# A change to a kernel

A Trainium2 kernel in Tile. Each change is traced through the code before it is run; then its result is given, and at the end why.

## The inputs

From the reference program:

~~~python
D_MODEL = 1024
BATCH = 1
SEQ = 256
DEPTH = 2
HEAD_DIM = 64
MIX_WIDTH = D_MODEL
DIFF_WIDTH = MIX_WIDTH // 2
DIFF_HEADS = DIFF_WIDTH // (2 * HEAD_DIM)
SWA_WIDTH = MIX_WIDTH - DIFF_WIDTH
SWA_Q_HEADS = SWA_WIDTH // HEAD_DIM
SWA_KV_HEADS = 2
SWA_GROUP = SWA_Q_HEADS // SWA_KV_HEADS
WINDOW = 128
BLOCK = 128
D_FF = ((8 * D_MODEL // 3 + 127) // 128) * 128
ROPE_THETA = 10000.0
ALPHA = (2.0 * DEPTH) ** 0.25
BETA = (8.0 * DEPTH) ** -0.25
LN_EPS = 1e-5
RMS_EPS = 1e-5
DQ = DIFF_HEADS * 2 * HEAD_DIM
DK = DIFF_HEADS * 2 * HEAD_DIM
DV = DIFF_HEADS * 2 * HEAD_DIM
SQ = SWA_Q_HEADS * HEAD_DIM
SK = SWA_KV_HEADS * HEAD_DIM
SV = SWA_KV_HEADS * HEAD_DIM
IN_COLS = DQ + DK + DV + SQ + SK + SV
kernel_name = "hymba_diffattn_swa_macaron_deepnorm_encoder"
_drawn_inputs = setup_inputs
def setup_inputs(seed: int = 0) -> dict:
    key = jax.random.key(seed)
    ks = jax.random.split(key, 14)
    f32 = jnp.float32
    x = jax.random.normal(ks[0], (BATCH, SEQ, D_MODEL), f32)
    positions = jnp.broadcast_to(jnp.arange(SEQ, dtype=jnp.int32)[None, :], (BATCH, SEQ))
    col_scale = jnp.concatenate([
        jnp.ones((DQ + DK,), f32), jnp.full((DV,), BETA, f32),
        jnp.ones((SQ + SK,), f32), jnp.full((SV,), BETA, f32)])
    w_in = jax.random.normal(ks[1], (DEPTH, D_MODEL, IN_COLS), f32) * (D_MODEL ** -0.5) * col_scale
    w_out = jax.random.normal(ks[2], (DEPTH, MIX_WIDTH, D_MODEL), f32) * (MIX_WIDTH ** -0.5) * BETA
    diff_lambda = jax.random.normal(ks[3], (DEPTH, 4, HEAD_DIM), f32) * 0.1
    diff_subln_g = 1.0 + 0.02 * jax.random.normal(ks[4], (DEPTH, 2 * HEAD_DIM), f32)
    swa_sink = 0.5 * jax.random.normal(ks[5], (DEPTH, SWA_Q_HEADS), f32)
    ffn1_w_in = jax.random.normal(ks[6], (DEPTH, D_MODEL, 2 * D_FF), f32) * (D_MODEL ** -0.5)
    ffn1_w_out = jax.random.normal(ks[7], (DEPTH, D_FF, D_MODEL), f32) * (D_FF ** -0.5) * BETA
    ffn2_w_in = jax.random.normal(ks[8], (DEPTH, D_MODEL, 2 * D_FF), f32) * (D_MODEL ** -0.5)
    ffn2_w_out = jax.random.normal(ks[9], (DEPTH, D_FF, D_MODEL), f32) * (D_FF ** -0.5) * BETA
    ln_g = 1.0 + 0.02 * jax.random.normal(ks[10], (DEPTH, 3, D_MODEL), f32)
    ln_b = 0.02 * jax.random.normal(ks[11], (DEPTH, 3, D_MODEL), f32)
    return {"x": x, "positions": positions, "w_in": w_in, "w_out": w_out,
            "diff_lambda": diff_lambda, "diff_subln_g": diff_subln_g, "swa_sink": swa_sink,
            "ffn1_w_in": ffn1_w_in, "ffn1_w_out": ffn1_w_out,
            "ffn2_w_in": ffn2_w_in, "ffn2_w_out": ffn2_w_out,
            "ln_g": ln_g, "ln_b": ln_b}
def setup_inputs(seed=0):
    import zlib
    import numpy as np
    out = dict(_drawn_inputs(seed))
    spreads = {}
    factors = {'diff_lambda': 5.643, 'diff_subln_g': 8.0, 'swa_sink': 8.0}
    for name, (base, spread) in spreads.items():
        noise = np.random.default_rng([zlib.crc32(name.encode()), seed]).standard_normal(out[name].shape)
        drawn = base * np.exp(spread * noise) if base else spread * noise
        out[name] = __import__('jax').numpy.asarray(drawn.astype(out[name].dtype))
    for name, factor in factors.items():
        out[name] = (out[name] * factor).astype(out[name].dtype)
    return out
~~~

## The kernel

This version passes the check below.

~~~python
import math
from contextlib import ExitStack
import concourse.bass as bass
import concourse.tile as tile
from concourse import mybir
from concourse.masks import make_identity
from concourse._compat import with_exitstack
F32 = mybir.dt.float32
F32R = mybir.dt.float32r
BF16 = mybir.dt.bfloat16
I32 = mybir.dt.int32
AF = mybir.ActivationFunctionType
ALU = mybir.AluOpType
AX = mybir.AxisListType
PSUM = bass.MemoryType.PSUM
PE = mybir.EngineType.PE
ACT = mybir.EngineType.Activation
DVE = mybir.EngineType.DVE
P = 128
SEQ = 256
D = 1024
KT = D // P
DFF = 2816
JT = DFF // P
DEPTH = 2
HD = 64
ALPHA = (2.0 * DEPTH) ** 0.25
LN_EPS = 1e-5
RMS_EPS = 1e-5
SCALE = HD ** -0.5
NEG = -(2.0 ** 100)
MAGIC = 1.5 * 2.0 ** 23
TAIL = 4
SPLIT = 3
TCUT = 2
LOOK = 8
NB = 4
LATER = 100
WARM = 9
STR = (0, 1, 2, 3, 4, 5, 6, 7, 8)
MIX = 13
ORDER = """
P dq 0 2; P dk 0 1; P dq 0 1; P dk 0 2; X; P dq 0 1; P dk 0 1; P dk 1 1; P dq 1 1; P dk 1 1; P dq 1 1; P dk 1 1;
P dq 1 1; P dk 1 1; P dv 1 1; P sk 0 2; P dq 1 1; P sk 1 1; T dk 0; T dq 0; P sk 1 2; P sk 0 1; T dk 1; P sq 1
1; P sk 0 1; S d 0; S d 0; T dq 1; P sk 1 1; P dv 1 1; P sq 0 1; P dv 0 1; P dv 1 1; P sq 0 1; P dv 1 1; S d 1;
S d 1; T sk 0; P sq 0 2; A 0 0; T sk 1; P dv 0 3; A 0 1; T sq 0; V 0; S s 0; A 1 0; S s 0; A 1 1; G; P sq 1 2; Y
0; P sq 1 1; V 1; O 0 2; T sq 1; O 0 2; B 0 0; S s 1; B 0 1; Y 1; W 0 0; W 0 1; S s 1; O 1 1; O 0 1; O 1 1; O 0
3; B 1 0; B 1 1; W 1 0; W 1 1; O 1 2; Z; O 1 4
"""
class Weights:
    def __init__(self, tc, pool, tmp, srcs):
        self.tc, self.nc, self.pool, self.tmp, self.srcs = tc, tc.nc, pool, tmp, srcs
        self.made, self.late = [], None
    def _halves(self, i, raw, nm=""):
        nc = self.nc
        n = raw.shape[-1]
        tag, bufs = ("", LOOK + 1) if n == 1024 else ("f", 2)
        wh = self.pool.tile([P, n], F32R, tag="wh" + tag, name=f"wh{i}{nm}", bufs=bufs)
        wl = self.pool.tile([P, n], F32R, tag="wl" + tag, name=f"wl{i}{nm}", bufs=bufs)
        nc.scalar.copy(wh, raw)
        with self.tc.high_priority(-LATER):
            nc.vector.tensor_tensor(wl, raw, wh.bitcast(F32), ALU.subtract)
        return [tuple(w[:, c : c + 512] for w in (wh, wl)) for c in range(0, n, 512)]
    def _make_pair(self, i):
        dv = self.nc.vector
        kind = self.srcs[i][0]
        a, b = slice(0, 512), slice(512, 1024)
        if kind == "Sb":
            r0, r1, ta = (self.pool.tile([P, 1024], F32, tag="raw", name=f"raw{i}{c}", bufs=5) for c in "abt")
            for r, src in zip((r0, r1), self.srcs[i][1:]):
                self.nc.sync.dma_start(r, src)
            self.pair = r0, r1, ta
            with self.tc.high_priority(-LATER // 2):
                dv.tensor_tensor(ta[:, a], r0[:, b], r0[:, a], ALU.subtract)
                dv.tensor_tensor(ta[:, b], r0[:, b], r1[:, b], ALU.add)
            self.made.append(self._halves(i, r1, "b"))
        elif kind == "St":
            r0, r1, ta = self.pair
            t4 = self.tmp.tile([P, 512], F32, tag="tmp", name=f"t4_{i}")
            with self.tc.high_priority(-LATER // 2):
                dv.tensor_tensor(r0[:, b], r1[:, b], ta[:, a], ALU.add)
                dv.tensor_tensor(t4, r1[:, a], r0[:, b], ALU.subtract)
            self.pair = r0, t4
            self.made.append(self._halves(i, ta, "t"))
        else:
            r0, t4 = self.pair
            self.made.append(self._halves(i, r0, "a") + self._halves(i, t4, "f"))
    def _make(self, i, hold=False):
        nc = self.nc
        if isinstance(self.srcs[i][0], str) and self.srcs[i][0] != "A":
            return self._make_pair(i)
        by_dma = isinstance(self.srcs[i], tuple) and self.srcs[i][0] == "A"
        raw = self.pool.tile([P, 1024], F32, tag="raw", name=f"raw{i}", bufs=5)
        wh = self.pool.tile([P, 1024], F32R, tag="wh", name=f"wh{i}", bufs=LOOK + 1)
        wl = self.pool.tile([P, 1024], F32R, tag="wl", name=f"wl{i}", bufs=LOOK + 1)
        n = 512 if i < 3 else 1024
        src = self.srcs[i]
        if by_dma:
            nc.sync.dma_start(raw, src[1])
            nc.scalar.copy(wh, raw)
            self.late = wh, wl, src[1]
            self.made.append((wh, wl))
            if not hold:
                self.low_by_dma()
            return
        rows = src if isinstance(src, tuple) else (src,)
        for c in range(0, 1024, n):
            s = slice(c, c + n)
            for q, r in enumerate(rows):
                h = P // len(rows)
                (nc.sync if i or c else nc.scalar).dma_start(raw[q * h : (q + 1) * h, s], r[:, s])
            with self.tc.high_priority(0 if i < 3 else -LATER):
                nc.scalar.copy(wh[:, s], raw[:, s])
                nc.vector.tensor_tensor(wl[:, s], raw[:, s], wh[:, s].bitcast(F32), ALU.subtract)
        self.made.append((wh, wl))
    def upto(self, n, hold=False):
        while len(self.made) < min(n, len(self.srcs)):
            self._make(len(self.made), hold)
    def low_by_dma(self):
        if self.late:
            wh, wl, src = self.late
            self.nc.scalar.mul(wl, wh.bitcast(F32), -1.0)
            self.nc.gpsimd.dma_start(wl, src, accum_op=ALU.add)
            self.late = None
    def get(self, i, hold=False):
        self.upto(i + LOOK + 1, hold)
        return self.made[i]
@with_exitstack
def encoder_kernel(
    ctx: ExitStack,
    tc: tile.TileContext,
    x_tok: bass.AP,
    x_tr: bass.AP,
    pos: bass.AP,
    inv: bass.AP,
    f1_b: bass.AP,
    f1_in: bass.AP,
    f1_out: bass.AP,
    m_in: bass.AP,
    m_in2: bass.AP,
    m_out: bass.AP,
    f2_b: bass.AP,
    f2_in: bass.AP,
    f2_out: bass.AP,
    lam_v: bass.AP,
    sub_g: bass.AP,
    sink: bass.AP,
    ln_g: bass.AP,
    ln_b: bass.AP,
    out: bass.AP,
):
    nc = tc.nc
    ctx.enter_context(tc.manual_schedule(engines={PE}))
    cp = ctx.enter_context(tc.tile_pool(name="cp", bufs=1))
    wp = ctx.enter_context(tc.tile_pool(name="wp", bufs=1))
    gp = ctx.enter_context(tc.tile_pool(name="gp", bufs=11))
    xp = ctx.enter_context(tc.tile_pool(name="xp", bufs=5))
    tp = ctx.enter_context(tc.tile_pool(name="tp", bufs=9))
    sp = ctx.enter_context(tc.tile_pool(name="sp", bufs=4))
    ps = ctx.enter_context(tc.tile_pool(name="ps", bufs=8, space=PSUM))
    mm = nc.tensor.matmul
    dv = nc.vector
    tail = [k for k in range(JT) if k // 2 not in STR]
    assert len(tail) == TAIL and len(STR) == JT - MIX
    def ffn_rows(b, w_in, w_out):
        row = lambda k: w_out[k * P : (k + 1) * P, :]
        rows = [b[k] for k in range(KT)]
        for j in range(NB, JT):
            cols = [w_in[j - NB, s] for s in range(2)]
            if j < MIX:
                rows += cols
            else:
                q = STR[j - MIX]
                rows += [("Sb", row(2 * q), row(2 * q + 1)), ("St",), cols[0], ("Sa",), ("A", cols[1]) if j < JT - 1 else cols[1]]
        return rows + [row(k) for k in tail]
    srcs = []
    for l in range(DEPTH):
        srcs += ffn_rows(f1_b[l], f1_in[l], f1_out[l])
        for c in range(3):
            srcs += [m_in[l, c, q] for q in range(4)]
        srcs += [m_in2[l, q] for q in range(2)]
        srcs += [m_in[l, 3, q] for q in range(4)]
        srcs += [m_out[l, k * P : (k + 1) * P, :] for k in range(KT // 2)]
        srcs += [tuple(m_out[l, 512 + 256 * v + HD * n : 512 + 256 * v + HD * (n + 1), :] for v in range(2))
                 for n in range(KT // 2)]
        srcs += ffn_rows(f2_b[l], f2_in[l], f2_out[l])
    W = Weights(tc, wp, tp, srcs)
    wi = 0
    xx = cp.tile([P, KT, 2, 2, P], F32R, name="xx")
    warm = cp.tile([P, 1], F32, name="warm")
    nc.gpsimd.memset(warm, 0.0)
    nc.scalar.activation(warm, warm, AF.Silu)
    one = nc.const_aps.tensor
    wps = ps.tile([P, 512], F32, tag="b", name="wps")
    for _ in range(WARM):
        mm(wps, one(1.0, [P, P], BF16), one(1.0, [P, 512], BF16), start=True, stop=True)
    def load_xt(k0, k1):
        k = slice(k0, k1)
        xr = tp.tile([P, 2, k1 - k0, P], F32, tag="tmp", name=f"xr{k0}")
        nc.sync.dma_start(xr, x_tr[:, :, k, :])
        xv = xr.rearrange("p t k c -> p k t c")
        dv.tensor_copy(xx[:, k, 0], xv)
        dv.tensor_tensor(xx[:, k, 1], xv, xx[:, k, 0].bitcast(F32), ALU.subtract)
    for k0, k1 in ((0, 1), (1, 2), (2, 4), (4, 6), (6, 8)):
        load_xt(k0, k1)
        W.upto(k1)
    x = []
    def load_x():
        for t in range(2):
            xt = xp.tile([P, D], F32, tag="x", name=f"x_in{t}")
            nc.sync.dma_start(xt, x_tok[t * P : (t + 1) * P, :])
            x.append(xt)
    ident = cp.tile([P, P], F32, name="ident")
    make_identity(nc, ident)
    mask = cp.tile([P, 3, P], F32, name="mask")
    nc.gpsimd.memset(mask, 0.0)
    nc.gpsimd.affine_select(out=mask[:, 2, :], in_=mask[:, 2, :], compare_op=ALU.is_ge, fill=NEG,
                            base=0, pattern=[[-1, P]], channel_multiplier=1)
    nc.gpsimd.affine_select(out=mask[:, 0, :], in_=mask[:, 0, :], compare_op=ALU.is_ge, fill=NEG,
                            base=0, pattern=[[1, P]], channel_multiplier=-1)
    mask = mask.rearrange("p a b -> p (a b)")
    mhalf = cp.tile([P, 4], F32, name="mhalf")
    nc.gpsimd.memset(mhalf, -0.5)
    pos_i = cp.tile([P, 2], I32, name="pos_i")
    inv_t = cp.tile([P, 32], F32, name="inv_t")
    cos_t = cp.tile([P, 2, 2, HD], F32, name="cos_t")
    sin_t = cp.tile([P, 2, 2, HD], F32, name="sin_t")
    def rotary():
        nc.sync.dma_start(pos_i, pos)
        nc.sync.dma_start(inv_t, inv.partition_broadcast(P))
        pos_f = cp.tile([P, 2], F32, name="pos_f")
        dv.tensor_copy(pos_f, pos_i)
        rt = tp.tile([P, 7, 2, 32], F32, tag="tmp", name="rt")
        a, d2, d1, d0, n, th, r = (rt[:, i] for i in range(7))
        for t in range(2):
            dv.tensor_scalar(a[:, t, :], inv_t, pos_f[:, t : t + 1], None, ALU.mult)
        def rnd(o, i, f):
            dv.tensor_scalar(o, i, f, MAGIC, ALU.mult, ALU.add)
            dv.tensor_scalar(o, o, MAGIC, None, ALU.subtract)
        def fma(o, i, f, b):
            dv.scalar_tensor_tensor(o, i, f, b, ALU.mult, ALU.add)
        two_pi = 2.0 * math.pi
        def parts(v, e):
            hi = round(v * 2.0 ** e) / 2.0 ** e
            return hi, v - hi
        ds = ((d2, 24), (d1, 17), (d0, 10))
        rho = {}
        for d, e in ds:
            rnd(d, a, 2.0 ** -e)
            fma(a, d, -(2.0 ** e), a)
            rho[e] = _centred(e)
        fma(th, d2, rho[24], a)
        fma(th, d1, rho[17], th)
        fma(th, d0, rho[10], th)
        rnd(n, th, 1.0 / two_pi)
        pa, pb = parts(two_pi, 13)
        fma(r, n, -pa, a)
        for d, e in ds:
            fma(r, d, parts(rho[e], 13)[0], r)
        fma(r, n, -pb, r)
        for d, e in ds:
            fma(r, d, parts(rho[e], 13)[1], r)
        lim = 3.1415925
        dv.tensor_scalar(r, r, lim, -lim, ALU.min, ALU.max)
        dv.tensor_scalar(a, r, -1.0, None, ALU.mult)
        dv.tensor_tensor(a, a, r, ALU.max)
        dv.tensor_scalar(a, a, -1.0, math.pi / 2, ALU.mult, ALU.add)
        nc.scalar.activation(sin_t[:, 1, :, 32:64], r, AF.Sin)
        nc.scalar.activation(cos_t[:, 1, :, 0:32], a, AF.Sin)
        dv.tensor_copy(cos_t[:, 1, :, 32:64], cos_t[:, 1, :, 0:32])
        dv.tensor_scalar(sin_t[:, 1, :, 0:32], sin_t[:, 1, :, 32:64], -1.0, None, ALU.mult)
        for tab in (cos_t, sin_t):
            dv.tensor_scalar(tab[:, 0], tab[:, 1], SCALE, None, ALU.mult)
    def load_gb(l, n):
        gt = gp.tile([P, D], F32, tag="g", name=f"lng{l}{n}")
        nc.sync.dma_start(gt, ln_g[l, n].partition_broadcast(P))
        bt = gp.tile([P, D], F32, tag="g", name=f"lnb{l}{n}")
        nc.sync.dma_start(bt, ln_b[l, n].partition_broadcast(P))
        return gt, bt
    def to_xt(src, t, nm, hs=(0, 1), gain=None):
        with tc.high_priority():
            for h in hs:
                tr = ps.tile([P, 4, P], F32, tag="b", name=f"tr_{nm}{t}{h}")
                for i in range(4):
                    c = (4 * h + i) * P
                    nc.tensor.transpose(tr[:, i, :], src[:, c : c + P], ident)
                dh = xx[:, 4 * h : 4 * h + 4, 0, t, :]
                dl = xx[:, 4 * h : 4 * h + 4, 1, t, :]
                if gain is None:
                    nc.scalar.copy(dh, tr)
                    dv.tensor_tensor(dl, tr, dh.bitcast(F32), ALU.subtract)
                else:
                    nc.scalar.mul(dh, tr, gain)
                    dv.scalar_tensor_tensor(dl, tr, gain, dh.bitcast(F32), ALU.mult, ALU.subtract)
    def layer_norm(acc, t, c, gb, nm, last=False):
        with tc.high_priority():
            z = xp.tile([P, D], F32, tag="x", name=f"x_{nm}{t}")
            st = sp.tile([P, len(acc), 6], F32, tag="st", name=f"st_{nm}{t}")
            for i, (s, a, *_) in enumerate(acc):
                dv.scalar_tensor_tensor(z[:, s], a, c / ALPHA, x[t][:, s], ALU.mult, ALU.add)
            for i, (s, *_) in enumerate(acc):
                dv.bn_stats(st[:, i, :], z[:, s])
            mv = sp.tile([P, 2], F32, tag="mv", name=f"mv_{nm}{t}")
            dv.bn_aggr(mv, st.rearrange("p a b -> p (a b)"))
            rs = sp.tile([P, 1], F32, tag="rs", name=f"rs_{nm}{t}")
            dv.tensor_scalar(rs, mv[:, 1:2], LN_EPS / (ALPHA * ALPHA), None, ALU.add)
            nc.gpsimd.tensor_tensor(rs, rs, mhalf[:, 0:1], ALU.pow)
            for h in range(2):
                s = slice(512 * h, 512 * h + 512)
                dv.scalar_tensor_tensor(z[:, s], z[:, s], mv[:, 0:1], gb[0][:, s], ALU.subtract, ALU.mult)
            for i, (a, b) in enumerate(((0, 512), (512, 768), (768, 1024)) if last and t else ((0, 512), (512, 1024))):
                s = slice(a, b)
                dv.scalar_tensor_tensor(z[:, s], z[:, s], rs, gb[1][:, s], ALU.mult, ALU.add)
                if last:
                    (nc.scalar if i == 2 else nc.sync).dma_start(out[t * P : (t + 1) * P, s], z[:, s])
        x[t] = z
    def ffn(l, n, last=False):
        nonlocal wi
        nm = f"{l}{n}"
        gs, gvs, sm = {}, {}, {}
        def g_tile(q):
            gs[q] = gp.tile([P, 2, 2, SEQ], F32R, tag="g", name=f"g_{nm}_{q}")
        def first(ts, mid=None):
            hp = [[ps.tile([P, 512], F32, tag="b", name=f"hb_{nm}_{t}{s}") for s in range(2)] for t in ts]
            for k in range(KT):
                wh, wl = W.get(wi + k)
                parts = ((0, wh, 0), (0, wl, 1), (1, wh, 2))
                if wi + k < 3:
                    todo = [(t, hb, parts[e], s) for s in range(2) for e in (0, 2, 1) for t, hb in zip(ts, hp)]
                elif wi == 0 and k < KT - 1:
                    todo = [(t, hb, parts[e], s) for e in (0, 2, 1) for t, hb in zip(ts, hp) for s in range(2)]
                else:
                    todo = [(t, hb, p, s) for t, hb in zip(ts, hp) for p in parts for s in range(2)]
                for t, hb, (g, ww, e), s in todo:
                    mm(hb[s], xx[:, k, g, t, :], ww[:, 512 * s : 512 * s + 512],
                       start=(k == 0 and e == 0), stop=(k == KT - 1 and e == 2))
                if k == KT - 3 and mid is not None:
                    mid()
            out = []
            for t, hb in zip(ts, hp):
                sg = tp.tile([P, 512], F32, tag="tmp", name=f"sgb_{nm}_{t}")
                nc.scalar.activation(sg, hb[0], AF.Silu)
                gv = tp.tile([P, 512], F32, tag="tmp", name=f"gvb_{nm}_{t}")
                dv.tensor_tensor(gv, sg, hb[1], ALU.mult)
                out.append(gv)
            return out
        def first_t(gv, t):
            tr = ps.tile([P, 4, P], F32, tag="b", name=f"trg_{nm}{t}")
            for i in range(4):
                nc.tensor.transpose(tr[:, i, :], gv[:, i * P : (i + 1) * P], ident)
            for q in range(2):
                if not t:
                    g_tile(q)
                a = slice(t * P, (t + 1) * P)
                dh = gs[q][:, :, 0, a]
                nc.scalar.copy(dh, tr[:, 2 * q : 2 * q + 2, :])
                dv.tensor_tensor(gs[q][:, :, 1, a], tr[:, 2 * q : 2 * q + 2, :], dh.bitcast(F32), ALU.subtract)
                if q in STR:
                    if not t:
                        gvs[q] = tp.tile([P, 2, 2, P], F32, tag="tmp", name=f"gvt_{nm}_{q}")
                    nc.scalar.copy(gvs[q][:, :, t, :], tr[:, 2 * q : 2 * q + 2, :])
                    if t:
                        sums_of(q, *(gvs[q][:, i, u, :] for i in range(2) for u in range(2)))()
        def wide(h, w, flip=False):
            for k in range(KT):
                mm(h, w[0][:, k * P : (k + 1) * P], xx[:, k], start=(k == 0 and not flip),
                   stop=(k == KT - 1 and flip), skip_group_check=flip)
        def narrow(h, w, flip=False):
            for k in range(KT):
                mm(h[:, 1, :], w[1][:, k * P : (k + 1) * P], xx[:, k, 0], start=(k == 0 and flip),
                   stop=(k == KT - 1 and not flip), skip_group_check=flip)
        def gather(h, tl, s):
            nc.scalar.copy(tl[:, s], h[:, 1, :])
            dv.tensor_tensor(tl[:, s], h[:, 0, :], tl[:, s], ALU.add)
        def gated(j, tl):
            nc.scalar.activation(tl[:, 0], tl[:, 0], AF.Silu)
            gv = gvs[j] = tl[:, 1]
            dv.tensor_tensor(gv, tl[:, 0], gv, ALU.mult)
            parts_of(j, gv)()
        def parts_of(j, gv):
            q, jj = divmod(j, 2)
            if not jj:
                g_tile(q)
            n = P if q in STR and jj == 0 else SEQ
            nc.scalar.copy(gs[q][:, jj, 0, 0:n], gv[:, 0:n])
            dv.tensor_tensor(gs[q][:, jj, 1, 0:n], gv[:, 0:n], gs[q][:, jj, 0, 0:n].bitcast(F32), ALU.subtract)
            if q in STR and jj:
                return sums(q, gvs[j - 1], gv)
            return lambda: None
        def bank(j, s):
            return ps.tile([P, 2, SEQ], F32, tag="b", name=f"h{'gu'[s]}_{nm}_{j}")
        def tl_tile(j):
            return tp.tile([P, 2, SEQ], F32, tag="tmp", name=f"tl_{nm}_{j}")
        def half(j, s, tl, w):
            h = bank(j, s)
            wide(h, w)
            narrow(h, w)
            hc = tp.tile([P, 2, SEQ], F32, tag="tmp", name=f"hc_{nm}_{j}{s}")
            nc.scalar.copy(hc, h)
            dv.tensor_tensor(tl[:, s], hc[:, 0], hc[:, 1], ALU.add)
        def col(*js, flip=False):
            nonlocal wi
            ts = []
            for j in js:
                hs = [bank(j, s) for s in range(2)]
                tl = tl_tile(j)
                ws = [W.get(wi), W.get(wi + 1)]
                wi += 2
                ts.append((j, hs, tl, ws))
            one, two = (narrow, wide) if flip else (wide, narrow)
            for j, hs, tl, ws in ts:
                for s in range(2):
                    one(hs[s], ws[s], flip)
            for j, hs, tl, ws in ts:
                for s in range(2):
                    two(hs[s], ws[s], flip)
                    gather(hs[s], tl, s)
                gated(j, tl)
        def sums(q, g0, g1):
            return sums_of(q, g0[:, 0:P], g0[:, P:SEQ], g1[:, 0:P], g1[:, P:SEQ])
        def sums_of(q, a11, a21, a12, a22):
            f = tp.tile([P, 4, P], F32, tag="tmp", name=f"sf_{nm}_{q}")
            pool, tag = (xp, "x") if STR.index(q) < 3 else (gp, "g")
            s = pool.tile([P, 2, 4, P], F32R, tag=tag, name=f"s_{nm}_{q}")
            sh, sl = s[:, 0], s[:, 1]
            dv.tensor_tensor(f[:, 0], a21, a22, ALU.subtract)
            dv.tensor_tensor(f[:, 1], a11, f[:, 0], ALU.subtract)
            dv.tensor_tensor(f[:, 2], a21, a11, ALU.subtract)
            dv.tensor_tensor(f[:, 3], a12, f[:, 1], ALU.subtract)
            sm[q] = sh, sl
            def split():
                nc.scalar.copy(sh, f)
                dv.tensor_tensor(sl, f, sh.bitcast(F32), ALU.subtract)
            return split
        first_x = l == 0 and n == 0
        if first_x:
            g0, g1 = first((0, 1))
        else:
            (g0,) = first((0,), lambda: to_xt(x[1], 1, f"x{nm}"))
            (g1,) = first((1,))
        wi += KT
        if not first_x:
            first_t(g0, 0)
        col(NB)
        if first_x:
            first_t(g0, 0)
        first_t(g1, 1)
        def loads(j):
            nonlocal gb
            if first_x and j == NB + 2:
                load_x()
                rotary()
            if j == JT - 2:
                gb = load_gb(l, n)
                if n == 0:
                    load_mix(l)
        gb = None
        for j in range(NB + 1, MIX, 2):
            col(j, j + 1, flip=(j - NB) % 4 == 1)
            loads(j + 1)
        pp = {}
        def pair(i, ops):
            q = STR[i]
            sh, sl = sm[q]
            what = {2: (1, 0), 3: 3, 5: 0, 7: 2, 1: (0, 0), 6: 1, 4: (1, 1)}
            for c, (bh, bl) in ops:
                if c not in pp:
                    pp[c] = ps.tile([P, 512], F32, tag="b", name=f"pp_{nm}_{c}")
                v = what[c]
                if isinstance(v, tuple):
                    ah, al = (gs[q][:, v[0], e, v[1] * P : (v[1] + 1) * P] for e in range(2))
                else:
                    ah, al = sh[:, v], sl[:, v]
                for e, (g, ww) in enumerate(((ah, bh), (ah, bl), (al, bh))):
                    mm(pp[c], g, ww, start=(i == 0 and e == 0), stop=(c in (1, 5, 6, 7) and i == len(STR) - 1 and e == 2))
        with tc.manual_schedule(engines={ACT, DVE}):
            split = lambda: None
            W.get(wi)
            for i, j in enumerate(range(MIX, JT)):
                tl = tl_tile(j)
                w = W.made[wi : wi + 5]
                (b21, b22), (t1, t3), wg, (b11, t2, t4), wu = w
                pair(i, ((2, b21), (3, b22), (5, t1), (7, t3)))
                W.get(wi + 1, hold=True)
                half(j, 0, tl, wg)
                W.low_by_dma()
                W.get(wi + 2)
                if i:
                    split = parts_of(j - 1, gvs[j - 1])
                W.get(wi + 3)
                pair(i, ((1, b11), (6, t2), (4, t4)))
                half(j, 1, tl, wu)
                nc.scalar.activation(tl[:, 0], tl[:, 0], AF.Silu)
                gv = gvs[j] = tl[:, 1]
                dv.tensor_tensor(gv, tl[:, 0], gv, ALU.mult)
                split()
                split = lambda: None
                W.get(wi + 5)
                loads(j)
                wi += 5
            parts_of(JT - 1, gv)()
        kl = tail[-SPLIT]
        lo, hi = slice(0, 512), slice(512, 1024)
        c22 = ps.tile([P, 512], F32, tag="b", name=f"acc_{nm}_11")
        acc = [[(lo, pp[2], None, tail[-1]), (hi, pp[3], None, tail[-1])],
               [(lo, pp[4], None, tail[-1]), (hi, c22, tail[0], tail[-SPLIT - 1] if last else tail[-1])]]
        fin = acc[1]
        def step(k, w, t, todo):
            wh, wl = w
            q, kk = divmod(k, 2)
            gh = gs[q][:, kk, 0, t * P : (t + 1) * P]
            gl = gs[q][:, kk, 1, t * P : (t + 1) * P]
            for g, ww, e in ((gh, wh, 0), (gh, wl, 1), (gl, wh, 2)):
                for s, a, ka, kb in todo:
                    mm(a, g, ww[:, s], start=(k == ka and e == 0), stop=(k == kb and e == 2))
        v = tp.tile([P, 512], F32, tag="tmp", name=f"v_{nm}")
        c = 0.5 / ALPHA
        add = lambda xs, p: dv.scalar_tensor_tensor(xs, p, c, xs, ALU.mult, ALU.add)
        nc.scalar.copy(v, pp[1])
        add(x[0][:, lo], pp[1])
        dv.tensor_tensor(v, pp[6], v, ALU.add)
        u5 = tp.tile([P, 512], F32, tag="tmp", name=f"u_{nm}")
        dv.tensor_tensor(u5, pp[5], v, ALU.add)
        add(x[0][:, hi], u5)
        dv.tensor_tensor(v, pp[7], v, ALU.add)
        add(x[1][:, lo], v)
        dv.tensor_tensor(v, pp[5], v, ALU.add)
        add(x[1][:, hi], v)
        ws = []
        for k in tail:
            ws.append(W.get(wi))
            wi += 1
            step(k, ws[-1], 0, acc[0])
        layer_norm(acc[0], 0, 0.5, gb, nm, last)
        if last:
            fin = [acc[1][0]] + [(slice(o, o + 256), ps.tile([P, 256], F32, tag="b", name=f"acc_{nm}_1{o}"),
                                  kl, tail[-1]) for o in (512, 768)]
        todo = [(i, acc[1]) for i in range(TAIL - SPLIT)]
        todo += [(i, [c]) for c in fin for i in range(TAIL - SPLIT, TAIL)]
        for n_, (i, cs) in enumerate(todo):
            if n_ == len(todo) - TCUT and not last:
                to_xt(x[0], 0, f"y{nm}")
            step(tail[i], ws[i], 1, cs)
            if last and cs is acc[1] and i == TAIL - SPLIT - 1:
                s, a = acc[1][1][:2]
                dv.scalar_tensor_tensor(x[1][:, s], a, 0.5 / ALPHA, x[1][:, s], ALU.mult, ALU.add)
        layer_norm(fin, 1, 0.5, gb, nm, last)
    mixc = {}
    def load_mix(l):
        lv = sp.tile([P, 4, HD], F32, tag="lv", name=f"lv{l}", bufs=1)
        nc.sync.dma_start(lv, lam_v[l].partition_broadcast(P))
        gsb = sp.tile([P, 1], F32, tag="gsb", name=f"gsb{l}", bufs=1)
        nc.sync.dma_start(gsb, sub_g[l].rearrange("(p o) -> p o", o=1))
        snk = sp.tile([P, 8], F32, tag="snk", name=f"snk{l}", bufs=1)
        nc.sync.dma_start(snk, sink[l].partition_broadcast(P))
        mixc[l] = (lv, gsb, snk)
    def mixer(l):
        nonlocal wi
        lam_init = 0.8 - 0.6 * math.exp(-0.3 * l)
        lv, gsb, snk = mixc[l]
        lp = sp.tile([P, 2, HD], F32, tag="lp", name=f"lp{l}", bufs=1)
        lvv = lv.rearrange("p (a b) d -> p a b d", a=2)
        dv.tensor_tensor(lp, lvv[:, :, 0, :], lvv[:, :, 1, :], ALU.mult)
        ls = sp.tile([P, 2], F32, tag="ls", name=f"ls{l}", bufs=1)
        dv.tensor_reduce(ls, lp, AX.X, ALU.add)
        le = sp.tile([P, 2], F32, tag="le", name=f"le{l}", bufs=1)
        nlam = sp.tile([P, 1], F32, tag="nlam", name=f"nlam{l}", bufs=1)
        dv.tensor_scalar(gsb, gsb, 1.0 - lam_init, None, ALU.mult)
        qT = [gp.tile([P, 4, SEQ], F32R, tag="g", name=f"dqT{l}{i}") for i in range(2)]
        kT = [gp.tile([P, 4, SEQ], F32R, tag="g", name=f"dkT{l}{i}") for i in range(2)]
        sqT = [gp.tile([P, 4, SEQ], F32R, tag="g", name=f"sqT{l}{i}") for i in range(2)]
        sk2 = gp.tile([P, 2, SEQ], F32R, tag="g", name=f"skT{l}")
        skT = [sk2[:, i : i + 1, :] for i in range(2)]
        vs = sp.tile([P, 2, P], F32, tag="vs", name=f"vs{l}", bufs=1)
        vd = gp.tile([P, 2, 4 * P], F32, tag="g", name=f"vd{l}")
        def proj(w0, npc, t, nm):
            cols = 512 if npc == 4 else 256
            per = 1024 // cols
            pt = ps.tile([P, 512], F32, tag="b", name=f"pj_{l}_{nm}{t}")
            def part(k0):
                for k in (k0, k0 + 1):
                    wh, wl = W.get(w0 + k // per)
                    s = slice((k % per) * cols, (k % per) * cols + cols)
                    o = pt[:, 0:cols]
                    mm(o, xx[:, k, 0, t, :], wh[:, s], start=(k == 0), stop=False)
                    mm(o, xx[:, k, 0, t, :], wl[:, s], start=False, stop=False)
                    mm(o, xx[:, k, 1, t, :], wh[:, s], start=False, stop=(k == KT - 1))
            return pt, [lambda k=k: part(k) for k in range(0, KT, 2)]
        def rope_(pt, nh, t, nm, perm=False):
            w = nh * HD
            src = pt[:, 0:w].rearrange("p (h d) -> p h d", d=HD)
            m1 = tp.tile([P, 512], F32, tag="tmp", name=f"m1_{l}_{nm}{t}")
            m2 = tp.tile([P, 512], F32, tag="tmp", name=f"m2_{l}_{nm}{t}")
            r = tp.tile([P, 512], F32, tag="tmp", name=f"r_{l}_{nm}{t}")
            m1v = m1[:, 0:w].rearrange("p (h d) -> p h d", d=HD)
            m2v = m2[:, 0:w].rearrange("p (h d) -> p h d", d=HD)
            tab = int(nm[-1] == "k")
            c = cos_t[:, tab, t : t + 1, :].to_broadcast([P, nh, HD])
            dv.tensor_tensor(m1v, src, c, ALU.mult)
            sn = sin_t[:, tab, t : t + 1, :].to_broadcast([P, nh, HD]).rearrange("p h (x d) -> p h x d", x=2)
            dv.tensor_tensor(m2v.rearrange("p h (x d) -> p h x d", x=2),
                             src.rearrange("p h (x d) -> p h x d", x=2)[:, :, ::-1, :], sn, ALU.mult)
            if perm:
                pv = "p (kv i d) -> p kv i d"
                ro = r[:, 0:w].rearrange("p (i kv d) -> p kv i d", kv=2, d=HD)
                dv.tensor_tensor(ro, m1[:, 0:w].rearrange(pv, kv=2, d=HD), m2[:, 0:w].rearrange(pv, kv=2, d=HD), ALU.add)
            else:
                dv.tensor_tensor(r[:, 0:w], m1[:, 0:w], m2[:, 0:w], ALU.add)
            return r
        def rope(*a):
            with tc.high_priority():
                return rope_(*a)
        def transp(r, n, dst, t, nm):
            tr = ps.tile([P, 4, P], F32, tag="b", name=f"tq_{l}_{nm}{t}")
            for i in range(n):
                nc.tensor.transpose(tr[:, i, :], r[:, i * P : (i + 1) * P], ident)
            a = slice(t * P, (t + 1) * P)
            nc.scalar.copy(dst[0][:, :, a], tr[:, 0:n, :])
            dv.tensor_tensor(dst[1][:, :, a], tr[:, 0:n, :], dst[0][:, :, a].bitcast(F32), ALU.subtract)
        def qk(os, q, k, h, kh, qt):
            b = slice(qt * P, (qt + 1) * P)
            for i, (m, n) in enumerate(((0, 0), (0, 1), (1, 0))):
                for c, o in enumerate(os):
                    a = slice(64 * c, 64 * c + 64)
                    mm(o, q[m][a, h, b], k[n][a, kh, :], start=(i == 0), stop=(i == 2))
        lamd = []
        def diff_scores(qt, u):
            nm = f"{l}{qt}{u}"
            with tc.high_priority():
                sc = [ps.tile([P, 2, SEQ], F32, tag="b", name=f"sd{nm}{c}") for c in range(2)]
                for i in range(2):
                    qk([s[:, i, :] for s in sc], qT, kT, 2 * u + i, 2 * u + i, qt)
                mx = sp.tile([P, 4], F32, tag="mx", name=f"mxd{nm}")
                for c in range(2):
                    dv.tensor_reduce(mx[:, 2 * c : 2 * c + 2], sc[c], AX.X, ALU.max, negate=True)
                e = gp.tile([P, 2, 2, SEQ], F32, tag="g", name=f"ed{nm}")
                den = sp.tile([P, 4], F32, tag="den", name=f"dd{nm}", bufs=8)
                for c in range(2):
                    for i in range(2):
                        q = 2 * c + i
                        ex = nc.scalar.activation(e[:, c, i, :], sc[c][:, i, :], AF.Exp, bias=mx[:, q : q + 1],
                                                  accum_out=den[:, q : q + 1])
                if not lamd:
                    lamd.append(lam(ex))
                rc = sp.tile([P, 2], F32, tag="rc", name=f"rd{nm}", bufs=8)
                dv.reciprocal(rc, den[:, 2:4])
                wt = sp.tile([P, 2], F32, tag="wt", name=f"wt{nm}")
                dv.scalar_tensor_tensor(wt, den[:, 0:2], nlam, rc, ALU.mult, ALU.mult)
                ep = sp.tile([P, 2], F32, tag="ep", name=f"ep{nm}", bufs=8)
                dv.scalar_tensor_tensor(ep, den[:, 0:2], RMS_EPS, den[:, 0:2], ALU.mult, ALU.mult)
                for i in range(2):
                    dv.scalar_tensor_tensor(e[:, 0, i, :], e[:, 1, i, :], wt[:, i : i + 1], e[:, 0, i, :], ALU.mult, ALU.add)
            return e, ep
        def swa_scores(qt, u):
            nm = f"{l}{qt}{u}"
            with tc.high_priority():
                sc = [ps.tile([P, 2, SEQ], F32, tag="b", name=f"ss{nm}{v}") for v in range(2)]
                for i in range(2):
                    qk([s[:, i, :] for s in sc], sqT, skT, 2 * u + i, 0, qt)
                mx = sp.tile([P, 4], F32, tag="mx", name=f"mxs{nm}")
                sk = snk.rearrange("p (v u i) -> p u v i", v=2, u=2)[:, u]
                for i in range(2):
                    for v in range(2):
                        q = 2 * v + i
                        dv.tensor_tensor_reduce(sc[v][:, i, :], sc[v][:, i, :], mask[:, (1 - qt) * P : (3 - qt) * P], 1.0, sk[:, v, i : i + 1],
                                                ALU.add, ALU.max, mx[:, q : q + 1])
                mx2 = mx.rearrange("p (v i) -> p v i", v=2)
                es = sp.tile([P, 4], F32, tag="es", name=f"es{nm}")
                es2 = es.rearrange("p (v i) -> p v i", v=2)
                dv.tensor_tensor(es2, sk, mx2, ALU.subtract)
                dv.tensor_scalar(mx, mx, -1.0, None, ALU.mult)
                nc.scalar.activation(es, es, AF.Exp)
                e = gp.tile([P, 2, 2, SEQ], F32, tag="g", name=f"esw{nm}")
                den = sp.tile([P, 4], F32, tag="den", name=f"ds{nm}", bufs=8)
                for i in range(2):
                    for v in range(2):
                        q = 2 * v + i
                        nc.scalar.activation(e[:, v, i, :], sc[v][:, i, :], AF.Exp, bias=mx[:, q : q + 1],
                                             accum_out=den[:, q : q + 1])
                rc = sp.tile([P, 4], F32, tag="rc", name=f"rs{nm}", bufs=8)
                dv.tensor_tensor(rc, den, es, ALU.add)
                dv.reciprocal(rc, rc)
                for i in range(2):
                    for v in range(2):
                        q = 2 * v + i
                        dv.tensor_scalar(e[:, v, i, :], e[:, v, i, :], rc[:, q : q + 1], None, ALU.mult)
            return e
        def trans_p(e0, e1, nm):
            tr = ps.tile([P, 2, 2, P], F32, tag="b", name=f"tp{nm}")
            for i, ee in enumerate((e0, e1)):
                for k in range(2):
                    nc.tensor.transpose(tr[:, i, k, :], ee[:, k * P : (k + 1) * P], ident)
            pT = tp.tile([P, 2, 2, P], F32, tag="tmp", name=f"pT{nm}")
            nc.scalar.copy(pT, tr)
            return pT
        def diff_pv(qt, units, pTs, y):
            with tc.high_priority():
                o = ps.tile([P, 4, P], F32, tag="b", name=f"od{l}{qt}")
                sq = sp.tile([P, 4], F32, tag="sq", name=f"sq{l}{qt}")
                f = sp.tile([P, 4], F32, tag="f", name=f"f{l}{qt}")
                for u in range(2):
                    for i in range(2):
                        hd = 2 * u + i
                        for k in range(2):
                            mm(o[:, hd, :], pTs[u][:, i, k, :], vd[:, k, hd * P : (hd + 1) * P], start=(k == 0), stop=(k == 1))
                for hd in range(4):
                    jk = tp.tile([P, P], F32, tag="jk", name=f"jk{l}{qt}{hd}", bufs=1)
                    nc.scalar.activation(jk, o[:, hd, :], AF.Square, accum_out=sq[:, hd : hd + 1])
                for u in range(2):
                    w = slice(2 * u, 2 * u + 2)
                    dv.scalar_tensor_tensor(f[:, w], sq[:, w], 1.0 / (2 * HD), units[u][1], ALU.mult, ALU.add)
                nc.gpsimd.tensor_tensor(f, f, mhalf, ALU.pow)
                for hd in range(4):
                    nc.scalar.mul(y[:, hd * P : (hd + 1) * P], o[:, hd, :], f[:, hd : hd + 1])
        def swa_pv(qt, units):
            o = ps.tile([P, 4, P], F32, tag="b", name=f"os{l}{qt}")
            pTs = {}
            def tr_(u):
                for v in range(2):
                    e = units[u]
                    pTs[u, v] = trans_p(e[:, v, 0, :], e[:, v, 1, :], f"s{l}{qt}{u}{v}")
            def mm_(u):
                for k in range(2):
                    for v in range(2):
                        a = slice(v * HD, (v + 1) * HD)
                        mm(o[a, 2 * u : 2 * u + 2, :], vs[:, k, a], pTs[u, v][:, :, k, :], start=(k == 0), stop=(k == 1))
            def part(op, n):
                with tc.high_priority():
                    if op == "B":
                        tr_(n)
                    else:
                        mm_(n)
                    if op == "W" and n == 1:
                        dh = xx[:, 4:8, 0, qt, :]
                        nc.scalar.copy(dh, o)
                        dv.tensor_tensor(xx[:, 4:8, 1, qt, :], o, dh.bitcast(F32), ALU.subtract)
            return part
        wq, wk, wv, wsk, wsq, wo = wi, wi + 4, wi + 8, wi + 12, wi + 14, wi + 18
        wi += 26
        def lam(behind):
            ex = nc.scalar.activation(le, ls, AF.Exp)
            info = mybir.DependencyInfo(mybir.DependencyClass.NoSync, mybir.DependencyReason.DATA)
            tc.add_manual_dep(ex.ins, behind.ins.name, info, reason="one table")
            dv.tensor_tensor(nlam, le[:, 1:2], le[:, 0:1], ALU.subtract)
            dv.tensor_scalar(nlam, nlam, lam_init, None, ALU.subtract)
        y = [xp.tile([P, D], F32, tag="x", name=f"y{l}{t}") for t in range(2)]
        w0 = {"dq": wq, "dk": wk, "dv": wv, "sk": wsk, "sq": wsq}
        dst = {"dq": (qT, 4), "dk": (kT, 4), "sk": (skT, 1), "sq": (sqT, 4)}
        pj, r, units, pTs, sw, acc, done = {}, {}, {}, {}, {}, {}, {}
        def do_p(nm, t, c):
            if (nm, t) not in pj:
                pj[nm, t] = proj(w0[nm], 2 if nm == "sk" else 4, t, nm)
            pt, parts = pj[nm, t]
            for _ in range(c):
                parts.pop(0)()
            if parts:
                return
            if nm == "dv":
                nc.scalar.copy(vd[:, t, :], pt)
            else:
                r[nm, t] = rope(pt, 2 if nm == "sk" else 8, t, nm, nm == "sq")
            if nm == "sk":
                nc.scalar.copy(vs[:, t, :], pt[:, P : 2 * P])
        def do_s(k, q):
            u = units.setdefault((k, q), [])
            u.append((diff_scores if k == "d" else swa_scores)(q, len(u)))
        def do_a(q, u):
            e, _ = units["d", q][u]
            with tc.high_priority():
                pTs.setdefault(q, {})[u] = (trans_p(e[:, 0, 0, :], e[:, 0, 1, :], f"d{l}{q}{u}"))
        def do_w(op, q, n):
            if q not in sw:
                sw[q] = swa_pv(q, units["s", q])
            sw[q](op, n)
        def do_o(t, c):
            if t not in acc:
                acc[t] = [ps.tile([P, 512], F32, tag="b", name=f"ao{l}{t}{h}") for h in range(2)]
            for k in range(done.get(t, 0), done.get(t, 0) + c):
                wh, wl = W.get(wo + k)
                for g, ww, e in ((0, wh, 0), (0, wl, 1), (1, wh, 2)):
                    for h in range(2):
                        s = slice(512 * h, 512 * h + 512)
                        mm(acc[t][h], xx[:, k, g, t, :], ww[:, s], start=(k == 0 and e == 0), stop=(k == KT - 1 and e == 2))
            done[t] = done.get(t, 0) + c
            if done[t] == KT:
                layer_norm([(slice(512 * h, 512 * h + 512), acc[t][h]) for h in range(2)], t, 1.0, gbs[0], f"{l}1")
        gbs = []
        heads = ("dq", "dk", "dv", "sk", "sq")
        log = []
        for tok in ORDER.split(";"):
            op, *ar = tok.split()
            ar = [int(v) if v.isdigit() else v for v in ar]
            full = lambda nm, t: sum(v[3] for v in log if v[:3] == ("P", nm, t)) == 4
            num = lambda *v: log.count(v)
            rows = lambda t: sum(v[2] for v in log if v[:2] == ("O", t))
            if op == "P":
                ok = ar[1] == 0 or num("X")
            elif op == "T":
                ok = full(*ar)
            elif op == "S":
                a = ar[0] if ar[0] == "d" else "s"
                ok = num("T", a + "k", 0) and num("T", a + "k", 1) and num("T", a + "q", ar[1])
            elif op == "A":
                ok = num("S", "d", ar[0]) > ar[1]
            elif op == "V":
                ok = num("A", ar[0], 0) and num("A", ar[0], 1) and full("dv", 0) and full("dv", 1)
            elif op == "B":
                ok = num("S", "s", ar[0]) > ar[1]
            elif op == "W":
                ok = num("B", ar[0], ar[1]) and (ar[1] == 0 or num("W", ar[0], 0) and all(full(nm, ar[0]) for nm in heads)) and full("sk", 0) and full("sk", 1)
            elif op == "Y":
                ok = all(full(nm, ar[0]) for nm in heads) and num("V", ar[0])
            elif op == "O":
                ok = num("Y", ar[0]) and num("G") and (rows(ar[0]) + ar[1] <= 4 or num("W", ar[0], 1))
            elif op == "Z":
                ok = rows(0) == KT
            else:
                ok = True
            if not ok:
                raise ValueError(f"out of order: {tok}")
            log.append((op, *ar))
            if op == "P":
                do_p(*ar)
            elif op == "T":
                nm, t = ar
                transp(r[nm, t], dst[nm][1], dst[nm][0], t, nm)
            elif op == "X":
                to_xt(x[1], 1, f"m{l}")
            elif op == "Z":
                to_xt(x[0], 0, f"z{l}")
            elif op == "S":
                do_s(*ar)
            elif op == "A":
                do_a(*ar)
            elif op == "V":
                diff_pv(ar[0], units["d", ar[0]], pTs[ar[0]], y[ar[0]])
            elif op in ("B", "W"):
                do_w(op, *ar)
            elif op == "Y":
                to_xt(y[ar[0]], ar[0], f"y{l}", (0,), gsb)
            elif op == "O":
                do_o(*ar)
            elif op == "G":
                gbs.append(load_gb(l, 1))
    for l in range(DEPTH):
        ffn(l, 0)
        mixer(l)
        ffn(l, 2, last=(l == DEPTH - 1))
def _centred(e):
    from decimal import Decimal, getcontext
    getcontext().prec = 60
    tp = 2 * Decimal("3.14159265358979323846264338327950288419716939937510582097494459")
    r = Decimal(2 ** e) % tp
    if r > tp / 2:
        r -= tp
    return float(r)
def kernel(**inputs):
    import numpy as _np
    import concourse.bacc as _bacc
    import concourse.tile as _tile
    from concourse import mybir as _mybir
    from concourse.bass_utils import run_bass_kernel_spmd as _run
    def a(n):
        return _np.asarray(inputs[n])
    x = a("x").reshape(SEQ, D)
    def ffn_in(w):
        w = w.reshape(DEPTH, KT, P, 2, JT, P)
        first = w[:, :, :, :, :NB].reshape(DEPTH, KT, P, 2 * NB * P)
        rest = w[:, :, :, :, NB:].transpose(0, 4, 3, 2, 1, 5).reshape(DEPTH, JT - NB, 2, P, KT * P)
        return first, rest
    f1_b, f1_in = ffn_in(a("ffn1_w_in"))
    f2_b, f2_in = ffn_in(a("ffn2_w_in"))
    w_in = a("w_in")
    m_in = w_in[:, :, :2048].reshape(DEPTH, 4, 2, P, 4, 512).transpose(0, 4, 1, 3, 2, 5).reshape(DEPTH, 4, 4, P, 1024)
    m_in2 = w_in[:, :, 2048:].reshape(DEPTH, 2, 4, P, 256).transpose(0, 1, 3, 2, 4).reshape(DEPTH, 2, P, 1024)
    inv = _np.power(_np.float32(10000.0), -_np.arange(0, HD, 2, dtype=_np.float32) / _np.float32(HD)).astype(_np.float32)
    ins = [
        ("x_tok", x),
        ("x_tr", x.reshape(2, P, KT, P).transpose(3, 0, 2, 1)),
        ("pos", a("positions").reshape(2, P).T),
        ("inv", inv),
        ("f1_b", f1_b),
        ("f1_in", f1_in),
        ("f1_out", a("ffn1_w_out")),
        ("m_in", m_in),
        ("m_in2", m_in2),
        ("m_out", a("w_out")),
        ("f2_b", f2_b),
        ("f2_in", f2_in),
        ("f2_out", a("ffn2_w_out")),
        ("lam_v", a("diff_lambda")),
        ("sub_g", a("diff_subln_g")),
        ("sink", a("swa_sink")),
        ("ln_g", a("ln_g")),
        ("ln_b", a("ln_b")),
    ]
    nc = _bacc.Bacc("TRN2", target_bir_lowering=False, num_devices=1)
    arrays, args = {}, []
    for name, v in ins:
        v = _np.ascontiguousarray(v)
        arrays[f"in_{name}_dram"] = v
        args.append(nc.dram_tensor(f"in_{name}_dram", v.shape, _mybir.dt.from_np(v.dtype), kind="ExternalInput").ap())
    args.append(nc.dram_tensor("out_0_dram", (SEQ, D), F32, kind="ExternalOutput").ap())
    with _tile.TileContext(nc) as tc:
        encoder_kernel(tc, *args)
    r = _run(nc, [arrays], core_ids=[0])
    return r.results[0]["out_0_dram"].reshape(1, SEQ, D)
~~~

## The check

Each version is built for the chip and then run in the instruction-level simulator with its race detector on. The run must end, and the outputs must be finite and agree with the reference within bounds. A version can fail by a data race, a semaphore race, a deadlock, NaN or inf, wrong values, a read of memory that it has not written, or a refusal by the build. The simulator fills memory that was never written with NaN and refuses most reads of bytes that still belong to an earlier tile. Tile gives a tile its slot at its first write; tiles of one tag take their slots in the order in which the code first writes them, while other ready work may be reordered; a deadlock over slots is found when the kernel is built.

## Change 1, to the kernel above

~~~diff
--- before.py
+++ after.py
@@ -33,6 +33,7 @@
 TAIL = 4
 SPLIT = 3
 TCUT = 2
+FIRST = 2
 LOOK = 8
 NB = 4
 LATER = 100
@@ -473,6 +474,9 @@
                     ah, al = sh[:, v], sl[:, v]
                 for e, (g, ww) in enumerate(((ah, bh), (ah, bl), (al, bh))):
                     mm(pp[c], g, ww, start=(i == 0 and e == 0), stop=(c in (1, 5, 6, 7) and i == len(STR) - 1 and e == 2))
+        lo, hi = slice(0, 512), slice(512, 1024)
+        c = 0.5 / ALPHA
+        add = lambda xs, p: dv.scalar_tensor_tensor(xs, p, c, xs, ALU.mult, ALU.add)
         with tc.manual_schedule(engines={ACT, DVE}):
             split = lambda: None
             W.get(wi)
@@ -480,7 +484,8 @@
                 tl = tl_tile(j)
                 w = W.made[wi : wi + 5]
                 (b21, b22), (t1, t3), wg, (b11, t2, t4), wu = w
-                pair(i, ((2, b21), (3, b22), (5, t1), (7, t3)))
+                held = ((7, t3), (4, t4)) if j == JT - 1 else ()
+                pair(i, ((2, b21), (3, b22), (5, t1), (7, t3))[: 3 if held else 4])
                 W.get(wi + 1, hold=True)
                 half(j, 0, tl, wg)
                 W.low_by_dma()
@@ -488,7 +493,15 @@
                 if i:
                     split = parts_of(j - 1, gvs[j - 1])
                 W.get(wi + 3)
-                pair(i, ((1, b11), (6, t2), (4, t4)))
+                pair(i, ((1, b11), (6, t2), (4, t4))[: 2 if held else 3])
+                if held:
+                    v = tp.tile([P, 512], F32, tag="tmp", name=f"v_{nm}")
+                    u5 = tp.tile([P, 512], F32, tag="tmp", name=f"u_{nm}")
+                    nc.scalar.copy(v, pp[1])
+                    add(x[0][:, lo], pp[1])
+                    dv.tensor_tensor(v, pp[6], v, ALU.add)
+                    dv.tensor_tensor(u5, pp[5], v, ALU.add)
+                    add(x[0][:, hi], u5)
                 half(j, 1, tl, wu)
                 nc.scalar.activation(tl[:, 0], tl[:, 0], AF.Silu)
                 gv = gvs[j] = tl[:, 1]
@@ -500,7 +513,6 @@
                 wi += 5
             parts_of(JT - 1, gv)()
         kl = tail[-SPLIT]
-        lo, hi = slice(0, 512), slice(512, 1024)
         c22 = ps.tile([P, 512], F32, tag="b", name=f"acc_{nm}_11")
         acc = [[(lo, pp[2], None, tail[-1]), (hi, pp[3], None, tail[-1])],
                [(lo, pp[4], None, tail[-1]), (hi, c22, tail[0], tail[-SPLIT - 1] if last else tail[-1])]]
@@ -513,25 +525,19 @@
             for g, ww, e in ((gh, wh, 0), (gh, wl, 1), (gl, wh, 2)):
                 for s, a, ka, kb in todo:
                     mm(a, g, ww[:, s], start=(k == ka and e == 0), stop=(k == kb and e == 2))
-        v = tp.tile([P, 512], F32, tag="tmp", name=f"v_{nm}")
-        c = 0.5 / ALPHA
-        add = lambda xs, p: dv.scalar_tensor_tensor(xs, p, c, xs, ALU.mult, ALU.add)
-        nc.scalar.copy(v, pp[1])
-        add(x[0][:, lo], pp[1])
-        dv.tensor_tensor(v, pp[6], v, ALU.add)
-        u5 = tp.tile([P, 512], F32, tag="tmp", name=f"u_{nm}")
-        dv.tensor_tensor(u5, pp[5], v, ALU.add)
-        add(x[0][:, hi], u5)
+        ws = []
+        for i, k in enumerate(tail):
+            ws.append(W.get(wi))
+            wi += 1
+            step(k, ws[-1], 0, acc[0] if i < TAIL - FIRST else acc[0][:1])
+        for i in range(TAIL - FIRST, TAIL):
+            step(tail[i], ws[i], 0, acc[0][1:])
+        layer_norm(acc[0], 0, 0.5, gb, nm, last)
+        pair(len(STR) - 1, held)
         dv.tensor_tensor(v, pp[7], v, ALU.add)
         add(x[1][:, lo], v)
         dv.tensor_tensor(v, pp[5], v, ALU.add)
         add(x[1][:, hi], v)
-        ws = []
-        for k in tail:
-            ws.append(W.get(wi))
-            wi += 1
-            step(k, ws[-1], 0, acc[0])
-        layer_norm(acc[0], 0, 0.5, gb, nm, last)
         if last:
             fin = [acc[1][0]] + [(slice(o, o + 256), ps.tile([P, 256], F32, tag="b", name=f"acc_{nm}_1{o}"),
                                   kl, tail[-1]) for o in (512, 768)]
~~~

### Trace

1. The diff in order.
 - `FIRST = 2` is a new constant.
 - `lo`, `hi`, `c` and `add` move above the Strassen loop; no memory is touched.
 - On trip `j == JT - 1`, `held = ((7, t3), (4, t4))`, and the two `pair` calls are cut to (2, 3, 5) and (1, 6). Banks `pp[7]` and `pp[4]` and weight tiles t3 (tags `wh`/`wl`) and t4 (tags `whf`/`wlf`) are involved.
 - `v`, `u5` (tag `tmp`) and the updates of `x[0]` move into the last trip, inside `manual_schedule(engines={ACT, DVE})`.
 - The four tail steps for t=0 move ahead of the remaining adds. The last two are split so that `acc[0][0]` finishes before `acc[0][1]`.
 - `pair(len(STR) - 1, held)` follows `layer_norm(acc[0], ...)`; the `x[1]` adds come after it.

2. Names and slices. `c` at ffn level is 0.5/ALPHA. The `for c, (bh, bl)` of `pair` lives in `pair`, and the `c` in the `todo` comprehension is its own, so `add` keeps its constant. The cut `[: 3 if held else 4]` drops (7, t3) and `[: 2 if held else 3]` drops (4, t4); exactly those are in `held`. No product is lost or doubled.

3. Are the accumulations still right? For c=7 with i=8, start is False and stop is set at e=2. `pp[4]` gets its last product from the held pair, before the t=1 steps end it at `tail[-1]`=21. `acc[0]` uses `pp[2]` and `pp[3]`, whose pair products are issued earlier. Each half of `acc[0]` receives rows 18, 19, 20, 21 once: the first half in the first loop, the second half as 18, 19 and then 20, 21. Values agree with the earlier order.

4. PSUM. During the loop seven `pp` banks and one `half` bank make 8. `c22` can take the `half` bank when the copy into `hc` has read it. `pp[1]` and `pp[6]` are released by adds in the last trip, leaving banks for `to_xt`. No extra bank is required before the held pair, so this closes by count.

5. Is `u5` fed in time? `pp[5]` and `pp[1]`, `pp[6]` get their stops from the two cut pairs on this trip. Both precede `half(j, 1, ...)` on PE and need only `sm[8]`, `gs[8]` and weights already made. ACT's copy of `pp[1]` and the DVE adds therefore wait on PE only for work ahead of them.

6. Weight slots: how long does t3 now live? Call the last trip's `wi` b. Indices are b (`Sb`), b+1 (`St`, giving t1 and t3), b+2 (`cols[0]`), b+3 (`Sa`), b+4 (`cols[1]`) and b+5..b+8 (tail rows). `_halves` puts every 1024-wide tile in tag `wh`, `bufs=LOOK + 1` = 9, and `_make` does the same with one `wh` per index. So each index costs one of 9 slots. t4 is 512 wide and sits in the two-slot tag `whf`; the next `Sa` is far off, so t4 does no harm.

7. Which indices does the last trip make? `get(i)` makes through i+8.
 - `W.get(wi + 1, hold=True)`: b+9. Tile b is free after the first pair.
 - `W.get(wi + 2)`: b+10. With fixed rotation it would want b+1's slot. With a free pool it can take b+2's slot, since `half(j, 0, tl, wg)` has read it.
 - `W.get(wi + 3)`: b+11. With the free pool it takes b+3's slot after the cut pair with b11 and t2.
 - `W.get(wi + 5)`: b+12 and b+13. b+12 takes b+4's slot after `half(j, 1, tl, wu)`.
 For b+13 the live tiles are b+1 and b+5 through b+12, which is 9 of 9. Before the change b+1 was finished, and b+5..b+13 filled the 9 exactly.

8. Who can free a slot for b+13? b+1 is released by its last accessor, `pair(len(STR) - 1, held)`. b+5..b+8 are read again by the t=1 steps through `ws[i]`, later still. b+9..b+12 belong to the mixer. On PE, which is under `tc.manual_schedule(engines={PE})`, the held pair comes after all t=0 steps, including `step(tail[3], ...)`, k=21.

9. Does k=21 wait on anything behind b+13's write? `step(21)` reads `gs[10][:, 1, 0, 0:128]` and its low part. Those are written by `parts_of(JT - 1, gv)()`: an ACT copy and a DVE subtract. That call stands after `W.get(wi + 5)`, inside the same manual block for ACT and DVE. The write of b+13 is `nc.scalar.copy(wh[:, s], raw[:, s])`, on ACT, traced before the `parts_of` copy.
 With ACT kept in code order, the chain is: ACT copy of b+13 waits for b+1's slot; the slot waits for the held pair on PE; the held pair stands behind `step(21)`; `step(21)` waits for ACT's `parts_of` copy, which stands behind the copy of b+13. That is a closed cycle.

10. Could it open? Does b+13 exist? In `ffn(0, 0)` the sources after the tail are `m_in[0, c, q]`, many plain entries, so b+9..b+13 exist and take the ACT copy path. Only the final ffn lacks them. Could the `high_priority(-LATER)` around the copy push it behind `parts_of`? The block names ACT as manually scheduled, and `split` is placed by hand for code order; how priority acts inside it is not printed. The Trainium skill's PSUM page says ScalarE's and VectorE's queues are strict FIFO, so once emitted in that order nothing overtakes. Fixed rotation would meet the cycle earlier, at b+10, as that copy also precedes `parts_of`.

11. Remaining places. `gs[8]` and `sm[8]` live slightly longer, but the next `g` tiles come in the mixer, after the held pair. `tmp` has 9 slots for two `tl`, one or two `hc`, `v` and `u5`, so it does not bind.

12. Weighing. Arithmetic, start flags, banks and names hold. The fault is slot lifetime: t3 is kept across a prefetch that needs all 9 slots, and the release lies behind work that the blocked ACT must do. It is met in the first ffn under either slot policy, provided ACT follows code order. The forecast is a deadlock, found while the kernel is built.

Verdict before the run: it deadlocks (chance of passing: 12 in 100).

### Result

The version deadlocked.

~~~text
DeadlockException: Deadlock detected!
Tile gsb1_6712 (needed by I-6713, InstDMACopy from kernel.py::559) is waiting for a slot of tag 'gsb' of pool 'sp' (bufs=1); all of that tag's slots are held by gsb0_1855.
Tile snk1_6714 (needed by I-6715, InstDMACopy from kernel.py::561) is waiting for a slot of tag 'snk' of pool 'sp' (bufs=1); all of that tag's slots are held by snk0_1857.
Tile ls1_6940 (needed by I-6941, InstTensorReduce from kernel.py::571) is waiting for a slot of tag 'ls' of pool 'sp' (bufs=1); all of that tag's slots are held by ls0_2083.
Tile wh79_1952 (needed by I-1955, InstTensorCopy from kernel.py::114) is waiting for a slot of tag 'wh' of pool 'wp' (bufs=9); all of that tag's slots are held by wh67t_1704, wh71_1793, wh72_1801, wh73_1838, wh74_1844, wh75_1870, wh76_1896, wh77_1905, wh78_1946.
Tile raw84_2112 (needed by I-2115, InstDMACopy from kernel.py::112) is waiting for a slot of tag 'raw' of pool 'wp' (bufs=5); all of that tag's slots are held by raw79_1951, raw80_1967, raw81_1979, raw82_1988, raw83_2100.
If the tiles on a line above must be live at the same time, raise bufs= for their tag or give some of them another tag.
  line 910, in kernel: with _tile.TileContext(nc) as tc:
~~~

## Trying a fix

Step 9 found it. With b = 66, t3 is `wh67t_1704`, kept for the held pair; wh71 to wh78 fill the other eight of `bufs=9`; `wh79_1952`, from `W.get(wi + 5)`, is b+13. The last trip must stop prefetching at b+12 and leave b+13 to the tail's first `get`, after `parts_of` and outside ACT's code order.

~~~diff
--- before.py
+++ after.py
@@ -509,5 +509,5 @@
                 split()
                 split = lambda: None
-                W.get(wi + 5)
+                W.get(wi + (4 if held else 5))
                 loads(j)
                 wi += 5
~~~

The last trip now makes only index 78, which did get a slot in the failed run. The copy for 79 is traced after the last `parts_of`, where ACT may run other ready work, as it did for 80 to 82 before the change. Step 21 and then the held pair can proceed and free t3. No memory is added. The risk is a second wait, in the tail or the mixer, that this one hid; the slot counts there look unchanged. Chance of passing: 87 in 100.

The patched version passed the check.

The run confirms that the version builds and passes once the last trip stops at index 78; it was not run on a chip. The patch cures the fault for the check. It gives up the prefetch of index 79 ahead of the last `parts_of`; the held products stay. Holding back only `(4, t4)` was another place, untested, at the cost of part of the change.

"The last trip now makes only index 78" is false: its gets make 75 to 78, and only the patched line's own share is 78.

## Why change 1 failed

The rule comes from the code and the message: a prefetch whose write stands before other work on an engine kept in code order may not need a slot whose release waits for that work. In the passing kernel the first `pair` of the trip consumed t3, so its tile was free before the last prefetch and indices 71 to 79 fitted the nine slots.

On a chip. The build stops while the instructions are being ordered, so no program exists and nothing reaches a chip.

The trace in hindsight. Steps 6 to 9 decided it, and their count held. Step 11 is false in "the next `g` tiles come in the mixer, after the held pair": `parts_of(j - 1, gvs[j - 1])` on the last trip calls `g_tile(10)`, in tag `g`, before the held pair. This did not touch the verdict.

Steps 7 and 10 left open fixed rotation, with a stop at b+10; the message has wh76 (b+10) held and wh79 waiting, so free slots are reused. Step 10's doubt about `high_priority(-LATER)` inside the manual block rested on unprinted behaviour; the deadlock is consistent with code order, and so is the pass of the patched version. No second fault showed.

To carry over. When a change postpones the last read of a prefetched weight tile, recount the tag's live tiles at every later prefetch, and check whether the work that releases the tile waits on something ordered behind that prefetch's write on the same manually scheduled engine.
